# A change to a kernel

A Trainium2 kernel in Tile for eight cores. Each change is traced through the code before it is run; then its result is given, and at the end why.

## The inputs

From the reference program:

~~~python
D_MODEL = 2048
BATCH = 1
SEQ = 256
DEPTH = 1
HEAD_DIM = 128
MIX_WIDTH = D_MODEL
N_HEADS_TOTAL = MIX_WIDTH // HEAD_DIM
N_HEADS_SB = N_HEADS_TOTAL // 2
N_HEADS_DIL = N_HEADS_TOTAL - N_HEADS_SB
SB_WIDTH = N_HEADS_SB * HEAD_DIM
DIL_WIDTH = N_HEADS_DIL * HEAD_DIM
IN_WIDTH = 3 * (SB_WIDTH + DIL_WIDTH)
IN_SPLITS = (SB_WIDTH, 2 * SB_WIDTH, 3 * SB_WIDTH, 3 * SB_WIDTH + DIL_WIDTH, 3 * SB_WIDTH + 2 * DIL_WIDTH)
D_FF = -(-8 * D_MODEL // (3 * 256)) * 256
PLI_DIM = 256
BLOCK = 128
DIL_GROUPS = ((128, 1), (512, 4), (2048, 16))
NUM_BUCKETS = 32
MAX_DISTANCE = 2048
RMS_EPS = 1e-6
kernel_name = "hybrid_stickbreak_dilated_sandwich_trunk"
_first_inputs = setup_float32
_narrow_inputs = setup_float32
~~~

The reference program's inputs, by name, type and shape, before any split over the cores:

~~~text
x: bfloat16 [1, 256, 2048]
p: bfloat16 [1, 1, 256, 256]
ln_mix_pre: bfloat16 [1, 2048]
w_in: bfloat16 [1, 2048, 6144]
ln_head: bfloat16 [1, 2048]
w_out: bfloat16 [1, 2048, 2048]
ln_mix_post: bfloat16 [1, 2048]
rel_bias: bfloat16 [32, 8]
ln_ffn_pre: bfloat16 [1, 2048]
w_gate_up: bfloat16 [1, 2048, 11264]
w_down: bfloat16 [1, 5632, 2048]
ln_ffn_post: bfloat16 [1, 2048]
ln_pli: bfloat16 [1, 2048]
w_pli_gate: bfloat16 [1, 2048, 2048]
w_pli_proj: bfloat16 [1, 256, 2048]
~~~

## The kernel

This version passes the check below.

~~~python
import math
import ml_dtypes
import numpy as np
import concourse.bass as bass
from concourse import mybir
BF = mybir.dt.bfloat16
F16 = mybir.dt.float16
F32 = mybir.dt.float32
ACT = mybir.ActivationFunctionType
ALU = mybir.AluOpType
AX = mybir.AxisListType
ENG = mybir.EngineType
CORES = ("core_a", "core_b", "hbm")
GROUPS = [list(range(8))]
P = 128
KT = 16
EPS = 1e-6
NEG = -1.0e30
HS = 2.0 ** -5
ZS = 1.0 / math.sqrt(128.0)
OUTSTANDING = 3
def input_shard_spec():
    return {
        "w_in": (None, None, "hbm"),
        "ln_head": (None, "hbm"),
        "w_out": (None, "hbm", None),
        "rel_bias": (None, ("core_a", "core_b")),
        "w_down": (None, CORES, None),
        "w_pli_gate": (None, None, CORES),
        "w_pli_proj": (None, None, CORES),
    }
def _bucket(d):
    if d < 16:
        return d
    v = 16 + int(np.float32(np.log(np.float32(d) / np.float32(16))) / np.float32(math.log(2048 / 16)) * np.float32(16))
    return min(v, 31)
def _tables():
    onehot = np.zeros((2, 34, 383), np.float32)
    lnc = np.full((2, 383), NEG, np.float32)
    for j in range(383):
        d = j - 127
        if d > 0:
            lnc[0, j] = 0.0
        if d < 0:
            continue
        c = int(d <= 128) + int(d % 4 == 0) + int(d % 16 == 0)
        onehot[1, _bucket(d), j] = 1.0
        if c:
            lnc[1, j] = math.log(c)
    hi = lnc.astype(ml_dtypes.bfloat16).astype(np.float32)
    onehot[:, 32] = hi
    onehot[:, 33] = lnc - hi
    i = np.arange(P)
    ident = np.eye(P, dtype=np.float32)
    tri = -(i[:, None] >= i[None, :]).astype(np.float32)
    f32 = np.zeros((2, P, 257), np.float32)
    f32[0, :, 0:P] = tri
    f32[0, :, P:2 * P] = -1.0
    f32[0, :, 256] = EPS
    bf = np.zeros((2, P, 2 * P), np.float32)
    bf[:, :, 0:P] = ident[::-1]
    bf[1, :, P:] = ident
    h16 = np.zeros((2, P, P), np.float32)
    h16[1] = math.sqrt(EPS)
    return (onehot.astype(ml_dtypes.bfloat16), f32, bf.astype(ml_dtypes.bfloat16), h16.astype(np.float16),
            ident.astype(ml_dtypes.bfloat16))
def kernel(tc, ins, outs):
    nc = tc.nc
    out = outs[0]
    onehot_np, f32_np, bf_np, h16_np, id_np = _tables()
    onehot_d = nc.inline_tensor(onehot_np, name="c_onehot")
    f32_d = nc.inline_tensor(f32_np, name="c_f32")
    bf_d = nc.inline_tensor(bf_np, name="c_bf")
    h16_d = nc.inline_tensor(h16_np, name="c_h16")
    id_d = nc.inline_tensor(id_np, name="c_id")
    order = tc.manual_schedule(engines={ENG.PE, ENG.Activation, ENG.DVE, ENG.Pool, ENG.SP})
    with (
        tc.sbuf_pool(name="w", bufs=1) as wp,
        tc.sbuf_pool(name="c", bufs=1) as cp,
        tc.sbuf_pool(name="a", bufs=1) as ap,
        tc.psum_pool(name="big", bufs=4) as pb,
        tc.psum_pool(name="sm", bufs=2) as psm,
        tc.psum_pool(name="pz", bufs=2) as pz,
        tc.tile_pool(name="dr", bufs=1, space=bass.MemoryType.DRAM) as dp,
    ):
        def pair(shape, dt, nm):
            return [ap.tile(shape, dt, name=f"{nm}{h}") for h in range(2)]
        ys = pair([P, 8, KT, 16], BF, "ys")
        yr = pair([P, 8, KT, 16], BF, "yr")
        hs = pair([P, KT, 16], BF, "hs")
        hr = pair([P, 8, KT, 16], BF, "hr")
        rs = pair([P, 16], F32, "rs")
        rr = pair([P, 8, 16], F32, "rr")
        zs = ys
        zr = pair([P, 8, KT, 16], BF, "zr")
        us = pair([P, KT, 16], BF, "us")
        ur = pair([P, 8, KT, 16], BF, "ur")
        qs = pair([P, 16], F32, "qs")
        qr = pair([P, 8, 16], F32, "qr")
        os_ = pair([P, 256], BF, "os")
        orr = pair([P, 8, 256], BF, "or")
        shared = [t[:] for t in (*yr, *hr, *rr, *zr, *ur, *qr, *orr)]
        with tc.collective(replica_groups=GROUPS, shared_outs=shared, sems=16) as cc, order:
            sems = iter(cc.sems)
            def allgather(dst, src, pat):
                s = next(sems)
                inc = cc.remote_dma_broadcast_einops(dst[:], src[:], remote_sem=s, repeat=pat)
                cc.wait_inc(s, inc, acquire=[dst[:]])
            def alltoall(dst, src):
                s = next(sems)
                inc = cc.remote_dma_broadcast_einops(
                    dst[:].rearrange("p r k t -> p r (k t)"), src[:].rearrange("p r k t -> p r (k t)"),
                    remote_sem=s, rearrange="R p S f -> S p R f")
                cc.wait_inc(s, inc, acquire=[dst[:]])
            pid = nc.sync.partition_id()
            pid_g = nc.gpsimd.partition_id()
            par = pid & 1
            in_range = "the core index is in range(8)"
            grp = nc.s_assert_within(pid >> 1, 0, 3, skip_runtime_bounds_check_because=in_range)
            par_g = pid_g & 1
            grp_g = nc.s_assert_within(pid_g >> 1, 0, 3, skip_runtime_bounds_check_because=in_range)
            epool = tc.sbuf_pool(name="e", bufs=1)
            ep = epool.__enter__()
            tpool = tc.sbuf_pool(name="te", bufs=2)
            tp = tpool.__enter__()
            bulk = []
            def after(d, e, why):
                tc.add_manual_dep(
                    d.ins, e.ins.name,
                    mybir.DependencyInfo(mybir.DependencyClass.Sync, mybir.DependencyReason.DATA), reason=why)
            def load(o, i, gate=None):
                d = nc.sync.dma_start(out=o, in_=i)
                if gate is not None:
                    after(d, gate, "bulk load behind a send")
                if len(bulk) >= OUTSTANDING:
                    after(d, bulk[-OUTSTANDING], "bulk loads leave room for exchanges")
                bulk.append(d)
            x = ins["x"]
            xt = [ep.tile([P, 2048], BF, name=f"xt{b}") for b in range(2)]
            cid = cp.tile([P, P], BF, name="cid")
            grow = cp.tile([P, P], BF, name="grow")
            nc.gpsimd.memset(grow[:], 0.0)
            relb = cp.tile([34, 2], BF, name="relb")
            nc.gpsimd.memset(relb[32:34, :], 1.0)
            onehot = cp.tile([34, 383], BF, name="onehot")
            nc.scalar.dma_start(out=cid[:], in_=id_d[:, :])
            load(xt[0][:], x[0, 0:P, :])
            identb = cid[:]
            gains = ["ln_mix_pre", "ln_mix_post", "ln_ffn_pre", "ln_ffn_post", "ln_pli"]
            nc.scalar.dma_start(out=relb[0:32, :], in_=ins["rel_bias"][:, :])
            nc.scalar.dma_start(out=grow[0:16, :], in_=ins[gains[0]][0].rearrange("(k p) -> k p", p=P))
            nc.sync.dma_start(out=onehot[:], in_=onehot_d[bass.ds(par, 1), :, :].rearrange("a p n -> (a p) n"))
            cbf = cp.tile([P, 2 * P], BF, name="cbf")
            flip = cbf[:, 0:P]
            identd = cbf[:, P:2 * P]
            nc.gpsimd.dma_start(out=cbf[:], in_=bf_d[bass.ds(par_g, 1), :, :].rearrange("a p n -> (a p) n"))
            ones_1 = cp.tile([P, P], BF, name="ones_1")
            nc.vector.memset(ones_1[:], 1.0)
            ones_h = cp.tile([P, P], BF, name="ones_h")
            nc.vector.memset(ones_h[:], 1.0 / 128)
            ones_d = cp.tile([P, P], BF, name="ones_d")
            nc.vector.memset(ones_d[:], 1.0 / 2048)
            epst = cp.tile([P, 1], F32, name="epst")
            nc.vector.memset(epst[:], EPS)
            lnhs = cp.tile([P, 1], F32, name="lnhs")
            nc.vector.memset(lnhs[:], math.log(HS))
            nc.scalar.preload_act_table_set("natural_log_exp_and_others")
            w_in = ins["w_in"][0].rearrange("(k p) n -> p k n", p=P)
            win = []
            for s in range(3):
                t = ep.tile([P, KT, 256], BF, name=f"win{s}")
                for k in range(2):
                    load(t[:, 8 * k:8 * k + 8, :], w_in[:, 8 * k:8 * k + 8, bass.ds(grp * 256 + s * 1024, 256)])
                win.append(t)
                if s == 0:
                    load(xt[1][:], x[0, P:2 * P, :])
            wout = []
            for s in range(2):
                t = wp.tile([P, 2048], BF, name=f"wout{s}")
                load(t[:], ins["w_out"][0, bass.ds(grp * 256 + s * P, P), :])
                wout.append(t)
            wgu = ins["w_gate_up"][0].rearrange("(k p) n -> p k n", p=P)
            gu_w = []
            for j, n in enumerate((256, 448)):
                gu_w.append((wp.tile([P, KT, n], BF, name=f"wg{j}"), wp.tile([P, KT, n], BF, name=f"wu{j}")))
            def load_gu(j, i, ks=range(4), gate=None):
                c0, n, nch = ((0, 256, 2), (256, 448, 4))[j]
                t = gu_w[j][i]
                st = KT // nch
                for k in ks:
                    if k < nch:
                        load(t[:, st * k:st * k + st, :],
                             wgu[:, st * k:st * k + st, bass.ds(pid * 704 + 5632 * i + c0, n)], gate=gate)
                        gate = None
            load_gu(0, 0)
            load_gu(0, 1)
            def small(shape, dt=F32):
                return psm.tile(shape, dt, name="sm")
            def big(shape, dt=F32):
                return pb.tile(shape, dt, name="big")
            def rsqrt(dst, src, scale=1.0, bias=0.0, eps=None):
                nc.scalar.activation(out=dst, in_=src, func=ACT.Ln, scale=scale, bias=epst[:] if eps is None else eps)
                nc.scalar.activation(out=dst, in_=dst, func=ACT.Exp, scale=-0.5, bias=bias)
            def bck(a, n):
                return a.unsqueeze(2).to_broadcast([P, a.shape[1], n])
            ssx = cp.tile([P, 2, 4], F32, name="ssx")
            rx = cp.tile([P, 2], F32, name="rx")
            dg = [cp.tile([P, 2, P], BF, name=f"dg{b}") for b in range(2)]
            hT = ep.tile([P, KT, 256], F16, name="hT")
            gT = cp.tile([P, P], F32, name="gT")
            gT0 = cp.tile([P, 16], F32, name="gT0")
            def gain(i):
                return gT[:, 16 * i:16 * i + 16]
            bvs = cp.tile([2, 2, 383], BF, name="bvs")
            bvd = dp.tile([2, 2, 512], BF, name="bvd")
            tT = cp.tile([P, 2, 2, 256], BF, name="tT")
            def keep_warm(n):
                ps = big([P, P])
                for i in range(n):
                    nc.tensor.matmul(ps[:], lhsT=ones_1[:], rhs=ones_1[:], start=True, stop=True)
            keep_warm(44)
            bv_ps = small([2, 383])
            nc.tensor.matmul(bv_ps[:], lhsT=relb[:], rhs=onehot[:], start=True, stop=True)
            keep_warm(14)
            junk = [ys[b][:].rearrange("p r k t -> p (r k t)") for b in range(2)]
            nc.scalar.activation(out=junk[0][:, 0:1024], in_=xt[0][:, 0:1024], func=ACT.Square, accum_out=ssx[:, 0, 0:1])
            nc.vector.scalar_tensor_tensor(out=junk[0][:, 1024:2048], in0=xt[0][:, 1024:2048], scalar=1.0,
                                           in1=xt[0][:, 1024:2048], op0=ALU.mult, op1=ALU.mult,
                                           accum_out=ssx[:, 0, 1:2])
            nc.vector.tensor_tensor(out=ssx[:, 0, 2:3], in0=ssx[:, 0, 0:1], in1=ssx[:, 0, 1:2], op=ALU.add)
            nc.scalar.copy(out=bvs[:, 0], in_=bv_ps[:])
            nc.vector.tensor_tensor(out=bvs[:, 1], in0=bv_ps[:], in1=bvs[:, 0], op=ALU.subtract)
            cf32 = cp.tile([P, 257], F32, name="cf32")
            nc.gpsimd.dma_start(out=cf32[:], in_=f32_d[bass.ds(par_g, 1), :, :].rearrange("a p n -> (a p) n"))
            for i, g in enumerate(gains):
                if i:
                    nc.gpsimd.dma_start(out=grow[16 * i:16 * i + 16, :], in_=ins[g][0].rearrange("(k p) -> k p", p=P))
            lnh = ins["ln_head"][0].rearrange("(c p) -> c p", p=P)
            nc.gpsimd.dma_start(out=grow[80:82, :], in_=lnh[bass.ds(grp_g * 2, 2), :])
            tri = cf32[:, 0:P]
            negones = cf32[:, P:2 * P]
            epsh = cf32[:, 256:257]
            ones_s = cp.tile([P, P], F16, name="ones_s")
            nc.gpsimd.dma_start(out=ones_s[:], in_=h16_d[bass.ds(par_g, 1), :, :].rearrange("a p n -> (a p) n"))
            rsqrt(rx[:, 0:1], ssx[:, 0, 2:3], scale=1.0 / 2048, bias=lnhs[:])
            nc.scalar.dma_start(out=bvd[:, :, 0:383], in_=bvs[:])
            gps = small([P, 16], BF)
            nc.tensor.transpose(gps[:], grow[0:16, :], cid[0:16, 0:16])
            nc.vector.tensor_copy(out=gT0[:], in_=gps[:])
            def diag(b):
                nc.vector.tensor_scalar(out=dg[b][:, 0], in0=identb, scalar1=rx[:, b:b + 1], scalar2=None, op0=ALU.mult)
                nc.vector.scalar_tensor_tensor(out=dg[b][:, 1], in0=identb, scalar=rx[:, b:b + 1], in1=dg[b][:, 0],
                                               op0=ALU.mult, op1=ALU.subtract)
            def transpose_x(b, j):
                ps = big([P, 4, P])
                for k in range(4):
                    kt = 4 * j + k
                    for i in range(2):
                        nc.tensor.matmul(ps[:, k, :], lhsT=xt[b][:, kt * P:(kt + 1) * P], rhs=dg[b][:, i],
                                         start=(i == 0), stop=(i == 1))
                if j != 1:
                    nc.vector.tensor_tensor(out=hT[:, 4 * j:4 * j + 4, b * P:(b + 1) * P], in0=ps[:],
                                            in1=bck(gT0[:, 4 * j:4 * j + 4], P), op=ALU.mult)
                else:
                    for k in range(4):
                        kt = 4 * j + k
                        nc.scalar.activation(out=hT[:, kt, b * P:(b + 1) * P], in_=ps[:, k, :], func=ACT.Copy,
                                             scale=gT0[:, kt:kt + 1])
            diag(0)
            for j in range(4):
                transpose_x(0, j)
            bsrc = bvd[0:2, 0:2, 0:256]
            for i in range(2):
                nc.scalar.dma_start(out=tT[:, :, i], in_=bass.AP(tensor=bsrc.tensor, offset=bsrc.offset + 1024 * i,
                                                                 ap=[[1, P], [512, 2], [1, 256]]))
            nc.scalar.activation(out=junk[1], in_=xt[1][:], func=ACT.Square, accum_out=ssx[:, 1, 2:3])
            rsqrt(rx[:, 1:2], ssx[:, 1, 2:3], scale=1.0 / 2048, bias=lnhs[:])
            diag(1)
            xo = ep.tile([32, 2048], BF, name="xo")
            for h in range(2):
                nc.gpsimd.dma_start(out=xo[16 * h:16 * h + 16, :], in_=x[0, bass.ds(pid_g * 16 + h * P, 16), :])
            pt = ep.tile([P, 2, 256], BF, name="pt")
            nc.gpsimd.dma_start(out=pt[:], in_=ins["p"][0, 0].rearrange("(b p) n -> p b n", p=P))
            wpp = wp.tile([P, 2, 256], BF, name="wpp")
            nc.gpsimd.dma_start(out=wpp[:], in_=ins["w_pli_proj"][0].rearrange("(k p) n -> p k n", p=P))
            qkT = [ap.tile([P, 2, 256], F16, name=f"qk{s}") for s in range(2)]
            vt = ap.tile([P, 2, 256], F16, name="vt")
            def proj_qk(s, h, c):
                ps = big([P, P])
                for kt in range(KT):
                    nc.tensor.matmul(ps[:], lhsT=win[s][:, kt, c * P:(c + 1) * P], rhs=hT[:, kt, h * P:(h + 1) * P],
                                     start=(kt == 0), stop=(kt == KT - 1))
                nc.scalar.activation(out=qkT[s][:, c, h * P:(h + 1) * P], in_=ps[:], func=ACT.Copy,
                                     scale=(ZS / HS if s == 0 else 1.0 / HS))
            def proj_v(h):
                ps = big([P, 256])
                for kt in range(KT):
                    nc.tensor.matmul(ps[:], lhsT=hT[:, kt, h * P:(h + 1) * P], rhs=win[2][:, kt, :],
                                     start=(kt == 0), stop=(kt == KT - 1))
                nc.vector.tensor_scalar(out=vt[:, h], in0=ps[:], scalar1=1.0 / HS, scalar2=None, op0=ALU.mult)
            st = {}
            def att_z(h):
                nb = h + 1
                z = pz.tile([P, 2, nb, P], F32, name="z")
                first = True
                for c in range(2):
                    q = qkT[0][:, c, h * P:(h + 1) * P]
                    for kb in range(nb):
                        off = (h - kb) * P
                        nc.tensor.matmul(z[:, c, kb], lhsT=qkT[1][:, c, kb * P:(kb + 1) * P], rhs=q, start=first,
                                         stop=False, skip_group_check=True)
                        first = False
                        for i in range(2):
                            nc.tensor.matmul(z[:, c, kb], lhsT=flip, rhs=tT[:, i, c, off:off + P], start=False,
                                             stop=(i == 1 and kb == nb - 1 and c == 1), skip_group_check=True)
                zq = pz.tile([P, 2, nb, P], F32, name="z")
                first = True
                for c in range(2):
                    nc.tensor.matmul(zq[:, c], lhsT=qkT[0][:, c, h * P:(h + 1) * P], rhs=qkT[1][:, c, 0:nb * P],
                                     start=first, stop=False, skip_group_check=True)
                    first = False
                    for kb in range(nb):
                        off = (h - kb) * P
                        for i in range(2):
                            nc.tensor.matmul(zq[:, c, kb], lhsT=tT[:, i, c, off:off + P], rhs=flip, start=False,
                                             stop=(i == 1 and kb == nb - 1 and c == 1), skip_group_check=True)
                az = tp.tile([P, 2, 2, P], F32, name="az")[:, :, 0:nb]
                nc.scalar.activation(out=az, in_=z[:], func=ACT.Abs)
                nc.scalar.activation(out=az, in_=az, func=ACT.Exp, scale=-1.0)
                nc.scalar.activation(out=az, in_=az, func=ACT.Ln, bias=1.0)
                mx = tp.tile([P, 2], F32, name="mx")
                nc.vector.tensor_reduce(out=mx[:], in_=zq[:].rearrange("p c k t -> p c (k t)"), axis=AX.X, op=ALU.max,
                                        negate=True)
                dm = tp.tile([P, 2, P], BF, name="dm")
                for c in range(2):
                    nc.vector.tensor_scalar(out=dm[:, c], in0=identd, scalar1=mx[:, c:c + 1], scalar2=None,
                                            op0=ALU.mult)
                sp = tp.tile([P, 2, 2, P], F32, name="sp")[:, :, 0:nb]
                nc.vector.scalar_tensor_tensor(out=sp, in0=z[:], scalar=0.0, in1=az, op0=ALU.max, op1=ALU.add)
                st[h] = z, sp, dm
            def att_tri(h, cs=(0, 1)):
                z, sp, dm = st[h]
                nb = h + 1
                for c in cs:
                    for kb in range(nb):
                        nc.tensor.matmul(z[:, c, kb], lhsT=ones_1[:], rhs=dm[:, c], start=False, stop=False,
                                         skip_group_check=True)
                for c in cs:
                    for kb in range(nb):
                        nc.tensor.matmul(z[:, c, kb], lhsT=tri, rhs=sp[:, c, kb], start=False,
                                         stop=(kb == nb - 1 and c == 1), skip_group_check=True)
                    if nb == 2:
                        nc.tensor.matmul(z[:, c, 0], lhsT=negones, rhs=sp[:, c, 1], start=False, stop=(c == 1),
                                         skip_group_check=True)
            def att_exp(h):
                z, sp, dm = st[h]
                nb = h + 1
                a = tp.tile([P, 2, 2, P], F16, name="asb")[:, :, 0:nb]
                nc.scalar.activation(out=a, in_=z[:], func=ACT.Exp)
                st[h] = a
            def att_pv(h):
                a = st[h]
                nb = h + 1
                o_ps = small([P, 2, 2, P])
                for c in range(2):
                    for kb in range(nb):
                        nc.tensor.matmul(o_ps[:, 0, c], lhsT=vt[:, kb, c * P:(c + 1) * P], rhs=a[:, c, kb],
                                         start=(kb == 0), stop=(kb == nb - 1))
                for kb in range(nb):
                    nc.tensor.matmul(o_ps[:, 1], lhsT=ones_s[:], rhs=a[:, :, kb], start=(kb == 0), stop=(kb == nb - 1))
                sq = tp.tile([P, 2, 2, P], BF, name="hsq")
                nc.scalar.activation(out=sq[:], in_=o_ps[:], func=ACT.Square)
                st[h] = o_ps, sq
            oT = [ap.tile([P, 2, P], BF, name=f"oT{h}") for h in range(2)]
            def att_norm(h):
                o_ps, sq = st[h]
                ms = small([P, 2, P])
                for i in range(2):
                    nc.tensor.matmul(ms[:], lhsT=ones_h[:], rhs=sq[:, i], start=(i == 0), stop=(i == 1))
                r = tp.tile([P, 2, P], F32, name="hr_")
                rsqrt(r[:], ms[:], eps=epsh)
                for c in range(2):
                    nc.vector.scalar_tensor_tensor(out=oT[h][:, c], in0=o_ps[:, 0, c], scalar=gT[:, 80 + c:81 + c],
                                                   in1=r[:, c], op0=ALU.mult, op1=ALU.mult)
            def out_proj(h):
                for j in range(4):
                    ps = big([P, 4, P])
                    for k in range(4):
                        kt = 4 * j + k
                        for s in range(2):
                            nc.tensor.matmul(ps[:, k, :], lhsT=wout[s][:, kt * P:(kt + 1) * P], rhs=oT[h][:, s],
                                             start=(s == 0), stop=(s == 1))
                    dst = ys[h][:, :, 4 * j:4 * j + 4, :].rearrange("p r k t -> p k r t")
                    src = ps[:].rearrange("p k (r t) -> p k r t", r=8)
                    if j % 2:
                        nc.scalar.copy(out=dst, in_=src)
                    else:
                        nc.vector.tensor_copy(out=dst, in_=src)
                alltoall(yr[h], ys[h])
                sent["y", h] = cc.last_trigger
            sent = {}
            x2 = [ap.tile([P, KT, 16], F32, name=f"x2_{h}") for h in range(2)]
            xoT = ap.tile([P, 2, KT, 16], F32, name="xoT")
            gg = cp.tile([P, KT], F32, name="gg")
            xg = ap.tile([P, 2, KT, 16], F32, name="xg")
            def gains_t():
                gps = small([P, P], BF)
                nc.tensor.transpose(gps[:], grow[:], identb)
                nc.vector.tensor_copy(out=gT[:], in_=gps[:])
            def residual():
                nc.vector.tensor_tensor(out=gg[:], in0=gain(1), in1=gain(2), op=ALU.mult)
                xo_ps = small([P, KT, 32], BF)
                for kt in range(KT):
                    nc.tensor.transpose(xo_ps[:, kt, :], xo[:, kt * P:(kt + 1) * P], cid[0:32, 0:32])
                nc.vector.tensor_copy(out=xoT[:].rearrange("p h k t -> p k h t"),
                                      in_=xo_ps[:].rearrange("p k (h t) -> p k h t", h=2))
                for h in range(2):
                    nc.gpsimd.tensor_tensor(out=xg[:, h], in0=xoT[:, h], in1=bck(gain(2), 16), op=ALU.mult)
            hp = ap.tile([P, 2, 256], F32, name="hp")
            def pli_proj():
                p_ps = small([P, 2, 2, P], BF)
                for b in range(2):
                    for k in range(2):
                        nc.tensor.transpose(p_ps[:, k, b, :], pt[:, b, k * P:(k + 1) * P], identb)
                pT_ = ap.tile([P, 2, 2, P], BF, name="pT")
                nc.vector.tensor_copy(out=pT_[:], in_=p_ps[:])
                for c in range(2):
                    ps = small([P, 256])
                    for k in range(2):
                        nc.tensor.matmul(ps[:], lhsT=wpp[:, k, c * P:(c + 1) * P],
                                         rhs=pT_[:, k].rearrange("p b t -> p (b t)"), start=(k == 0), stop=(k == 1))
                    nc.vector.tensor_copy(out=hp[:, c], in_=ps[:])
            def bcr(r):
                return r.unsqueeze(1).to_broadcast([P, KT, 16])
            def stat(src):
                sq = cpool_t([P, KT, 16], BF, "csq")
                nc.scalar.activation(out=sq[:], in_=src, func=ACT.Square)
                ms = small([P, 16])
                for kt in range(KT):
                    nc.tensor.matmul(ms[:], lhsT=ones_d[:], rhs=sq[:, kt, :], start=(kt == 0), stop=(kt == KT - 1))
                return ms
            ctp = tc.sbuf_pool(name="ct", bufs=2)
            ctp_ = ctp.__enter__()
            def cpool_t(shape, dt, nm):
                return ctp_.tile(shape, dt, name=nm)
            def fold(rv):
                ps = pz.tile([P, KT, 16], F32, name="z")
                for r_ in range(8):
                    nc.tensor.matmul(ps[:], lhsT=identb, rhs=rv[:, r_], start=(r_ == 0), stop=(r_ == 7))
                return ps
            ch = {}
            def chain1_fold(h):
                ps = fold(yr[h])
                sq = cpool_t([P, KT, 16], BF, "csq")
                nc.scalar.activation(out=sq[:], in_=ps[:], func=ACT.Square)
                yh = cpool_t([P, KT, 16], F32, "yh")
                nc.vector.tensor_tensor(out=yh[:], in0=ps[:], in1=bck(gg[:], 16), op=ALU.mult)
                yg = cpool_t([P, KT, 16], F32, "yg")
                nc.vector.tensor_tensor(out=yg[:], in0=ps[:], in1=bck(gain(1), 16), op=ALU.mult)
                ch[h] = sq, yh, yg
            def chain1_a(h):
                sq, yh, yg = ch[h]
                ms = small([P, 16])
                for kt in range(KT):
                    nc.tensor.matmul(ms[:], lhsT=ones_d[:], rhs=sq[:, kt, :], start=(kt == 0), stop=(kt == KT - 1))
                r = cpool_t([P, 16], F32, "cr")
                rsqrt(r[:], ms[:])
                nc.vector.tensor_tensor(out=yh[:], in0=yh[:], in1=bcr(r[:]), op=ALU.mult)
                nc.vector.tensor_tensor(out=hs[h][:], in0=yh[:], in1=xg[:, h], op=ALU.add)
                allgather(hr[h], hs[h], "R p k t -> S p R k t")
                sent["h", h] = cc.last_trigger
                nc.vector.tensor_tensor(out=yg[:], in0=yg[:], in1=bcr(r[:]), op=ALU.mult)
                nc.vector.tensor_tensor(out=x2[h][:], in0=yg[:], in1=xoT[:, h], op=ALU.add)
            def chain1_b(h):
                ms = stat(x2[h][:])
                rsqrt(rs[h][:], ms[:])
                allgather(rr[h], rs[h], "R p t -> S p R t")
            def chain2(h):
                ps, sq, yg = z_ps[h]
                ms = small([P, 16])
                for kt in range(KT):
                    nc.tensor.matmul(ms[:], lhsT=ones_d[:], rhs=sq[:, kt, :], start=(kt == 0), stop=(kt == KT - 1))
                r = cpool_t([P, 16], F32, "cr")
                rsqrt(r[:], ms[:])
                nc.vector.tensor_tensor(out=yg[:], in0=yg[:], in1=bcr(r[:]), op=ALU.mult)
                nc.vector.tensor_tensor(out=us[h][:], in0=yg[:], in1=x2[h][:], op=ALU.add)
                allgather(ur[h], us[h], "R p k t -> S p R k t")
            def chain2_b(h):
                ms = stat(us[h][:])
                rsqrt(qs[h][:], ms[:])
                allgather(qr[h], qs[h], "R p t -> S p R t")
            for c in range(2):
                proj_qk(0, 0, c)
            for c in range(2):
                proj_qk(1, 0, c)
            att_z(0)
            proj_v(0)
            att_tri(0)
            att_exp(0)
            gains_t()
            transpose_x(1, 0)
            transpose_x(1, 1)
            att_pv(0)
            transpose_x(1, 2)
            transpose_x(1, 3)
            att_norm(0)
            proj_qk(0, 1, 0)
            residual()
            out_proj(0)
            load_gu(1, 0, gate=sent["y", 0])
            proj_qk(0, 1, 1)
            proj_qk(1, 1, 0)
            pli_proj()
            proj_qk(1, 1, 1)
            chain1_fold(0)
            att_z(1)
            chain1_a(0)
            load_gu(1, 1, gate=sent["h", 0])
            proj_v(1)
            att_tri(1)
            att_exp(1)
            fT = [ap.tile([P, 6, P], BF, name=f"fT{h}") for h in range(2)]
            def ffn_mix():
                nc.scalar.copy(out=wmx[:, :, 0:64], in_=gu_w[1][0][:, :, 384:448])
                nc.vector.tensor_copy(out=wmx[:, :, 64:128], in_=gu_w[1][1][:, :, 384:448])
            def up_tiles(j):
                tg, tu = gu_w[min(j, 1)]
                if j < 2:
                    return [(tg, 0), (tg, P), (tu, 0), (tu, P)]
                return [(tg, 256), (tu, 256), (wmx, 0)]
            up_ps = {}
            def ffn_up(h, j, tiles=None):
                if (h, j) not in up_ps:
                    up_ps[h, j] = big([P, 4, P])
                ps = up_ps[h, j]
                for i, (t, c0) in enumerate(up_tiles(j)):
                    if tiles is not None and i not in tiles:
                        continue
                    for kt in range(KT):
                        nc.tensor.matmul(ps[:, i, :], lhsT=t[:, kt, c0:c0 + P], rhs=hr[h][:, :, kt, :],
                                         start=(kt == 0), stop=(kt == KT - 1))
                return ps
            def ffn_act(h, j, ps):
                r2 = rr[h][:].rearrange("p r t -> p (r t)")
                def act(gv, uv, dst, n, np_, up0):
                    def r2b(p0):
                        return r2[p0:p0 + np_].unsqueeze(1).to_broadcast([np_, n, P])
                    g1 = tp.tile([P, 2, P], F32, name="g1")[0:np_, 0:n]
                    nc.vector.tensor_tensor(out=g1, in0=gv, in1=r2b(0), op=ALU.mult)
                    s1 = tp.tile([P, 2, P], F32, name="s1")[0:np_, 0:n]
                    nc.scalar.activation(out=s1, in_=g1, func=ACT.Exp, scale=-1.0)
                    u1 = tp.tile([P, 2, P], F32, name="u1")[0:np_, 0:n]
                    nc.vector.tensor_tensor(out=u1, in0=uv, in1=r2b(up0), op=ALU.mult)
                    nc.vector.tensor_tensor(out=u1, in0=u1, in1=g1, op=ALU.mult)
                    nc.scalar.activation(out=s1, in_=s1, func=ACT.Ln, bias=1.0)
                    nc.scalar.activation(out=s1, in_=s1, func=ACT.Exp, scale=-1.0)
                    nc.vector.tensor_tensor(out=dst, in0=s1, in1=u1, op=ALU.mult)
                if j < 2:
                    act(ps[:, 0:2], ps[:, 2:4], fT[h][:, 2 * j:2 * j + 2, :], 2, P, 0)
                else:
                    act(ps[:, 0:1], ps[:, 1:2], fT[h][:, 4:5, :], 1, P, 0)
                    act(ps[0:64, 2:3], ps[64:128, 2:3], fT[h][0:64, 5:6, :], 1, 64, 64)
            def ffn_down(h, j):
                ps = big([P, 4, P])
                for k in range(4):
                    kt = 4 * j + k
                    for c in range(6):
                        nc.tensor.matmul(ps[:, k, :], lhsT=wd[:, c, kt * P:(kt + 1) * P], rhs=fT[h][:, c, :],
                                         start=(c == 0), stop=(c == 5))
                for i in range(2):
                    dst = zs[h][:, :, 4 * j + 2 * i:4 * j + 2 * i + 2, :].rearrange("p r k t -> p k r t")
                    src = ps[:, 2 * i:2 * i + 2].rearrange("p k (r t) -> p k r t", r=8)
                    if i:
                        nc.scalar.copy(out=dst, in_=src)
                    else:
                        nc.vector.tensor_copy(out=dst, in_=src)
            def swap_z(h, k0, k1):
                s_ = next(sems)
                dst = zr[h][:, :, k0:k1, :]
                inc = cc.remote_dma_broadcast_einops(
                    dst.rearrange("p r k t -> p r (k t)"), zs[h][:, :, k0:k1, :].rearrange("p r k t -> p r (k t)"),
                    remote_sem=s_, rearrange="R p S f -> S p R f")
                cc.wait_inc(s_, inc, acquire=[dst])
            z_ps = {}
            def z_fold(h, k0, k1):
                if h not in z_ps:
                    z_ps[h] = pz.tile([P, KT, 16], F32, name="z"), tp.tile([P, KT, 16], BF, name="csq"), \
                        tp.tile([P, KT, 16], F32, name="yg")
                ps, sq, yg = z_ps[h]
                for r_ in range(8):
                    nc.tensor.matmul(ps[:, k0:k1], lhsT=identb, rhs=zr[h][:, r_, k0:k1], start=(r_ == 0), stop=(r_ == 7))
                nc.scalar.activation(out=sq[:, k0:k1], in_=ps[:, k0:k1], func=ACT.Square)
                nc.vector.tensor_tensor(out=yg[:, k0:k1], in0=ps[:, k0:k1], in1=bck(gT[:, 48 + k0:48 + k1], 16),
                                        op=ALU.mult)
            def pli_gain(q):
                nc.vector.tensor_tensor(out=wpg[:, 4 * q:4 * q + 4, :], in0=wpg[:, 4 * q:4 * q + 4, :],
                                        in1=bck(gT[:, 64 + 4 * q:68 + 4 * q], 256), op=ALU.mult)
            def pli_mm(h, cs, t=None):
                if t is None:
                    xs = tp.tile([P, 2, 8, 16], BF, name="xs")
                    nc.gpsimd.tensor_copy(out=xs[:].rearrange("p k r t -> p r k t"),
                                          in_=ur[h][:, :, bass.ds(pid_g * 2, 2), :])
                    th = tp.tile([P, 2, P], F32, name="th")
                    o1 = tp.tile([P, 2, P], BF, name="o1")
                    t = xs, th, o1, {}
                for c in cs:
                    g_ps = t[3][c] = big([P, P])
                    for kt in range(KT):
                        nc.tensor.matmul(g_ps[:], lhsT=wpg[:, kt, c * P:(c + 1) * P], rhs=ur[h][:, :, kt, :],
                                         start=(kt == 0), stop=(kt == KT - 1))
                return t
            def pli_sig(h, t, c):
                xs, th, o1, g_ps = t
                thc = th[:, c]
                nc.vector.tensor_tensor(out=thc, in0=g_ps[c][:], in1=qr[h][:].rearrange("p r t -> p (r t)"),
                                        op=ALU.mult)
                nc.scalar.activation(out=thc, in_=thc, func=ACT.Exp, scale=-1.0)
                nc.scalar.activation(out=thc, in_=thc, func=ACT.Ln, bias=1.0)
                nc.scalar.activation(out=thc, in_=thc, func=ACT.Exp, scale=-1.0)
                nc.vector.tensor_tensor(out=o1[:, c], in0=hp[:, c, h * P:(h + 1) * P], in1=thc, op=ALU.mult)
            def pli_fin(h, t, cs, dst):
                xs, th, o1, _ = t
                o_ps = small([P, len(cs), P])
                for i, c in enumerate(cs):
                    nc.tensor.matmul(o_ps[:, i, :], lhsT=xs[:, c].rearrange("p r t -> p (r t)"), rhs=identb,
                                     start=True, stop=False)
                    nc.tensor.matmul(o_ps[:, i, :], lhsT=o1[:, c, :], rhs=identb, start=False, stop=True)
                lo, hi = cs[0] * P, (cs[-1] + 1) * P
                nc.vector.tensor_copy(out=os_[h][:, lo:hi], in_=o_ps[:].rearrange("p c t -> p (c t)"))
                s_ = next(sems)
                inc = cc.remote_dma_broadcast_einops(dst, os_[h][:, lo:hi], remote_sem=s_, repeat="R p c -> S p R c")
                cc.wait_inc(s_, inc, acquire=[dst])
            att_pv(1)
            ffn_up(0, 0, [0])
            att_norm(1)
            ffn_up(0, 0, [1])
            out_proj(1)
            ffn_up(0, 0, [2])
            chain1_b(0)
            ctp.__exit__(None, None, None)
            tpool.__exit__(None, None, None)
            epool.__exit__(None, None, None)
            lpool = tc.sbuf_pool(name="l", bufs=1, reuse_waits="tile")
            lp = lpool.__enter__()
            tpool = tc.sbuf_pool(name="tl", bufs=2, reuse_waits="tile")
            tp = tpool.__enter__()
            ctp_ = tp
            wd = lp.tile([P, 6, 2048], BF, name="wd")
            for h in range(2):
                nc.vector.memset(fT[h][64:128, 5, :], 0.0)
            nc.vector.memset(wd[64:128, 5, :], 0.0)
            wdn = ins["w_down"][0]
            wpg = lp.tile([P, KT, 256], BF, name="wpg")
            wpgd = ins["w_pli_gate"][0].rearrange("(k p) n -> p k n", p=P)
            def load_late(gate):
                for k in range(5):
                    load(wd[:, k, :], wdn[k * P:(k + 1) * P, :], gate if k == 0 else None)
                load(wd[0:64, 5, :], wdn[640:704, :])
                for k in range(2):
                    load(wpg[:, 8 * k:8 * k + 8, :], wpgd[:, 8 * k:8 * k + 8, :])
            wmx = lp.tile([P, KT, P], BF, name="wmx")
            ffn_up(0, 0, [3])
            ffn_act(0, 0, up_ps[0, 0])
            ffn_up(0, 1, [0])
            chain1_fold(1)
            ffn_up(0, 1, [1])
            chain1_a(1)
            load_late(sent["h", 1])
            ffn_up(0, 1, [2, 3])
            ffn_mix()
            chain1_b(1)
            ffn_act(0, 1, up_ps[0, 1])
            g = ffn_up(0, 2)
            ffn_act(0, 2, g)
            for j in range(2):
                g = ffn_up(1, j)
                ffn_act(1, j, g)
            g = ffn_up(1, 2)
            ffn_act(1, 2, g)
            for q in range(4):
                pli_gain(q)
                ffn_down(0, q)
            swap_z(0, 0, 16)
            ffn_down(1, 0)
            ffn_down(1, 1)
            swap_z(1, 0, 8)
            z_fold(0, 0, 16)
            ffn_down(1, 2)
            chain2(0)
            ffn_down(1, 3)
            swap_z(1, 8, 16)
            z_fold(1, 0, 8)
            chain2_b(0)
            keep_warm(8)
            z_fold(1, 8, 16)
            keep_warm(5)
            chain2(1)
            g0 = pli_mm(0, [0, 1])
            chain2_b(1)
            pli_sig(0, g0, 0)
            pli_sig(0, g0, 1)
            pli_fin(0, g0, [0, 1], orr[0][:])
            g1 = pli_mm(1, [0])
            pli_mm(1, [1], g1)
            pli_sig(1, g1, 0)
            pli_sig(1, g1, 1)
            pli_fin(1, g1, [0], orr[1][:, :, 0:P])
            pli_fin(1, g1, [1], orr[1][:, :, P:256])
            for h in range(2):
                nc.sync.dma_start(out=out[0, h * P:(h + 1) * P, :], in_=orr[h][:].rearrange("p r c -> p (r c)"))
            tpool.__exit__(None, None, None)
            lpool.__exit__(None, None, None)
~~~

## The check

Each version is built for the chip and then run in the instruction-level simulator with its race detector on. The run must end, and the outputs must be finite and agree with the reference within bounds. A version can fail by a data race, a semaphore race, a deadlock, NaN or inf, wrong values, a read of memory that it has not written, or a refusal by the build. The simulator fills memory that was never written with NaN and refuses most reads of bytes that still belong to an earlier tile. Tile gives a tile its slot at its first write; tiles of one tag take their slots in the order in which the code first writes them, while other ready work may be reordered; a deadlock over slots is found when the kernel is built.

## Change 1, to the kernel above

~~~diff
--- before.py
+++ after.py
@@ -112,11 +112,8 @@
                     dst[:].rearrange("p r k t -> p r (k t)"), src[:].rearrange("p r k t -> p r (k t)"),
                     remote_sem=s, rearrange="R p S f -> S p R f")
                 cc.wait_inc(s, inc, acquire=[dst[:]])
-            pid = nc.sync.partition_id()
             pid_g = nc.gpsimd.partition_id()
-            par = pid & 1
             in_range = "the core index is in range(8)"
-            grp = nc.s_assert_within(pid >> 1, 0, 3, skip_runtime_bounds_check_because=in_range)
             par_g = pid_g & 1
             grp_g = nc.s_assert_within(pid_g >> 1, 0, 3, skip_runtime_bounds_check_because=in_range)
             epool = tc.sbuf_pool(name="e", bufs=1)
@@ -145,6 +142,9 @@
             onehot = cp.tile([34, 383], BF, name="onehot")
             nc.scalar.dma_start(out=cid[:], in_=id_d[:, :])
             load(xt[0][:], x[0, 0:P, :])
+            pid = nc.sync.partition_id()
+            par = pid & 1
+            grp = nc.s_assert_within(pid >> 1, 0, 3, skip_runtime_bounds_check_because=in_range)
             identb = cid[:]
             gains = ["ln_mix_pre", "ln_mix_post", "ln_ffn_pre", "ln_ffn_post", "ln_pli"]
             nc.scalar.dma_start(out=relb[0:32, :], in_=ins["rel_bias"][:, :])
@@ -166,19 +166,14 @@
             nc.vector.memset(lnhs[:], math.log(HS))
             nc.scalar.preload_act_table_set("natural_log_exp_and_others")
             w_in = ins["w_in"][0].rearrange("(k p) n -> p k n", p=P)
-            win = []
-            for s in range(3):
-                t = ep.tile([P, KT, 256], BF, name=f"win{s}")
+            win = [ep.tile([P, KT, 256], BF, name=f"win{i}") for i in range(3)]
+            wout = [wp.tile([P, 2048], BF, name=f"wout{i}") for i in range(2)]
+            def load_in(i):
                 for k in range(2):
-                    load(t[:, 8 * k:8 * k + 8, :], w_in[:, 8 * k:8 * k + 8, bass.ds(grp * 256 + s * 1024, 256)])
-                win.append(t)
-                if s == 0:
-                    load(xt[1][:], x[0, P:2 * P, :])
-            wout = []
-            for s in range(2):
-                t = wp.tile([P, 2048], BF, name=f"wout{s}")
-                load(t[:], ins["w_out"][0, bass.ds(grp * 256 + s * P, P), :])
-                wout.append(t)
+                    load(win[i][:, 8 * k:8 * k + 8, :],
+                         w_in[:, 8 * k:8 * k + 8, bass.ds(grp * 256 + i * 1024, 256)])
+            load_in(0)
+            load(xt[1][:], x[0, P:2 * P, :])
             wgu = ins["w_gate_up"][0].rearrange("(k p) n -> p k n", p=P)
             gu_w = []
             for j, n in enumerate((256, 448)):
@@ -192,8 +187,6 @@
                         load(t[:, st * k:st * k + st, :],
                              wgu[:, st * k:st * k + st, bass.ds(pid * 704 + 5632 * i + c0, n)], gate=gate)
                         gate = None
-            load_gu(0, 0)
-            load_gu(0, 1)
             def small(shape, dt=F32):
                 return psm.tile(shape, dt, name="sm")
             def big(shape, dt=F32):
@@ -218,10 +211,10 @@
                 ps = big([P, P])
                 for i in range(n):
                     nc.tensor.matmul(ps[:], lhsT=ones_1[:], rhs=ones_1[:], start=True, stop=True)
-            keep_warm(44)
+            keep_warm(30)
             bv_ps = small([2, 383])
             nc.tensor.matmul(bv_ps[:], lhsT=relb[:], rhs=onehot[:], start=True, stop=True)
-            keep_warm(14)
+            keep_warm(16)
             junk = [ys[b][:].rearrange("p r k t -> p (r k t)") for b in range(2)]
             nc.scalar.activation(out=junk[0][:, 0:1024], in_=xt[0][:, 0:1024], func=ACT.Square, accum_out=ssx[:, 0, 0:1])
             nc.vector.scalar_tensor_tensor(out=junk[0][:, 1024:2048], in0=xt[0][:, 1024:2048], scalar=1.0,
@@ -230,6 +223,17 @@
             nc.vector.tensor_tensor(out=ssx[:, 0, 2:3], in0=ssx[:, 0, 0:1], in1=ssx[:, 0, 1:2], op=ALU.add)
             nc.scalar.copy(out=bvs[:, 0], in_=bv_ps[:])
             nc.vector.tensor_tensor(out=bvs[:, 1], in0=bv_ps[:], in1=bvs[:, 0], op=ALU.subtract)
+            nc.sync.dma_start(out=bvd[:, :, 0:383], in_=bvs[:])
+            load_in(1)
+            bsrc = bvd[0:2, 0:2, 0:256]
+            for i in range(2):
+                nc.sync.dma_start(out=tT[:, :, i], in_=bass.AP(tensor=bsrc.tensor, offset=bsrc.offset + 1024 * i,
+                                                               ap=[[1, P], [512, 2], [1, 256]]))
+            load_in(2)
+            for i in range(2):
+                load(wout[i][:], ins["w_out"][0, bass.ds(grp * 256 + i * P, P), :])
+            load_gu(0, 0)
+            load_gu(0, 1)
             cf32 = cp.tile([P, 257], F32, name="cf32")
             nc.gpsimd.dma_start(out=cf32[:], in_=f32_d[bass.ds(par_g, 1), :, :].rearrange("a p n -> (a p) n"))
             for i, g in enumerate(gains):
@@ -243,7 +247,6 @@
             ones_s = cp.tile([P, P], F16, name="ones_s")
             nc.gpsimd.dma_start(out=ones_s[:], in_=h16_d[bass.ds(par_g, 1), :, :].rearrange("a p n -> (a p) n"))
             rsqrt(rx[:, 0:1], ssx[:, 0, 2:3], scale=1.0 / 2048, bias=lnhs[:])
-            nc.scalar.dma_start(out=bvd[:, :, 0:383], in_=bvs[:])
             gps = small([P, 16], BF)
             nc.tensor.transpose(gps[:], grow[0:16, :], cid[0:16, 0:16])
             nc.vector.tensor_copy(out=gT0[:], in_=gps[:])
@@ -269,10 +272,6 @@
             diag(0)
             for j in range(4):
                 transpose_x(0, j)
-            bsrc = bvd[0:2, 0:2, 0:256]
-            for i in range(2):
-                nc.scalar.dma_start(out=tT[:, :, i], in_=bass.AP(tensor=bsrc.tensor, offset=bsrc.offset + 1024 * i,
-                                                                 ap=[[1, P], [512, 2], [1, 256]]))
             nc.scalar.activation(out=junk[1], in_=xt[1][:], func=ACT.Square, accum_out=ssx[:, 1, 2:3])
             rsqrt(rx[:, 1:2], ssx[:, 1, 2:3], scale=1.0 / 2048, bias=lnhs[:])
             diag(1)
@@ -324,10 +323,15 @@
                         for i in range(2):
                             nc.tensor.matmul(zq[:, c, kb], lhsT=tT[:, i, c, off:off + P], rhs=flip, start=False,
                                              stop=(i == 1 and kb == nb - 1 and c == 1), skip_group_check=True)
+                st[h] = z, zq
+            def att_sp(h):
+                z, zq = st[h]
+                nb = h + 1
                 az = tp.tile([P, 2, 2, P], F32, name="az")[:, :, 0:nb]
                 nc.scalar.activation(out=az, in_=z[:], func=ACT.Abs)
                 nc.scalar.activation(out=az, in_=az, func=ACT.Exp, scale=-1.0)
                 nc.scalar.activation(out=az, in_=az, func=ACT.Ln, bias=1.0)
+                sp = tp.tile([P, 2, 2, P], F32, name="sp")[:, :, 0:nb]
                 mx = tp.tile([P, 2], F32, name="mx")
                 nc.vector.tensor_reduce(out=mx[:], in_=zq[:].rearrange("p c k t -> p c (k t)"), axis=AX.X, op=ALU.max,
                                         negate=True)
@@ -335,7 +339,6 @@
                 for c in range(2):
                     nc.vector.tensor_scalar(out=dm[:, c], in0=identd, scalar1=mx[:, c:c + 1], scalar2=None,
                                             op0=ALU.mult)
-                sp = tp.tile([P, 2, 2, P], F32, name="sp")[:, :, 0:nb]
                 nc.vector.scalar_tensor_tensor(out=sp, in0=z[:], scalar=0.0, in1=az, op0=ALU.max, op1=ALU.add)
                 st[h] = z, sp, dm
             def att_tri(h, cs=(0, 1)):
@@ -424,6 +427,9 @@
                         nc.tensor.transpose(p_ps[:, k, b, :], pt[:, b, k * P:(k + 1) * P], identb)
                 pT_ = ap.tile([P, 2, 2, P], BF, name="pT")
                 nc.vector.tensor_copy(out=pT_[:], in_=p_ps[:])
+                st["p"] = pT_
+            def pli_proj2():
+                pT_ = st["p"]
                 for c in range(2):
                     ps = small([P, 256])
                     for k in range(2):
@@ -456,10 +462,9 @@
                 yh = cpool_t([P, KT, 16], F32, "yh")
                 nc.vector.tensor_tensor(out=yh[:], in0=ps[:], in1=bck(gg[:], 16), op=ALU.mult)
                 yg = cpool_t([P, KT, 16], F32, "yg")
-                nc.vector.tensor_tensor(out=yg[:], in0=ps[:], in1=bck(gain(1), 16), op=ALU.mult)
-                ch[h] = sq, yh, yg
+                ch[h] = ps, sq, yh, yg
             def chain1_a(h):
-                sq, yh, yg = ch[h]
+                ps, sq, yh, yg = ch[h]
                 ms = small([P, 16])
                 for kt in range(KT):
                     nc.tensor.matmul(ms[:], lhsT=ones_d[:], rhs=sq[:, kt, :], start=(kt == 0), stop=(kt == KT - 1))
@@ -469,6 +474,7 @@
                 nc.vector.tensor_tensor(out=hs[h][:], in0=yh[:], in1=xg[:, h], op=ALU.add)
                 allgather(hr[h], hs[h], "R p k t -> S p R k t")
                 sent["h", h] = cc.last_trigger
+                nc.vector.tensor_tensor(out=yg[:], in0=ps[:], in1=bck(gain(1), 16), op=ALU.mult)
                 nc.vector.tensor_tensor(out=yg[:], in0=yg[:], in1=bcr(r[:]), op=ALU.mult)
                 nc.vector.tensor_tensor(out=x2[h][:], in0=yg[:], in1=xoT[:, h], op=ALU.add)
             def chain1_b(h):
@@ -494,6 +500,7 @@
             for c in range(2):
                 proj_qk(1, 0, c)
             att_z(0)
+            att_sp(0)
             proj_v(0)
             att_tri(0)
             att_exp(0)
@@ -509,16 +516,18 @@
             out_proj(0)
             load_gu(1, 0, gate=sent["y", 0])
             proj_qk(0, 1, 1)
+            pli_proj()
             proj_qk(1, 1, 0)
-            pli_proj()
             proj_qk(1, 1, 1)
             chain1_fold(0)
             att_z(1)
             chain1_a(0)
+            att_sp(1)
             load_gu(1, 1, gate=sent["h", 0])
             proj_v(1)
             att_tri(1)
             att_exp(1)
+            pli_proj2()
             fT = [ap.tile([P, 6, P], BF, name=f"fT{h}") for h in range(2)]
             def ffn_mix():
                 nc.scalar.copy(out=wmx[:, :, 0:64], in_=gu_w[1][0][:, :, 384:448])
@@ -661,24 +670,26 @@
             wmx = lp.tile([P, KT, P], BF, name="wmx")
             ffn_up(0, 0, [3])
             ffn_act(0, 0, up_ps[0, 0])
+            load_late(sent["y", 1])
             ffn_up(0, 1, [0])
             chain1_fold(1)
             ffn_up(0, 1, [1])
             chain1_a(1)
-            load_late(sent["h", 1])
             ffn_up(0, 1, [2, 3])
+            ffn_act(0, 1, up_ps[0, 1])
             ffn_mix()
+            g = ffn_up(0, 2, [0, 1])
             chain1_b(1)
-            ffn_act(0, 1, up_ps[0, 1])
-            g = ffn_up(0, 2)
+            g = ffn_up(0, 2, [2])
             ffn_act(0, 2, g)
             for j in range(2):
                 g = ffn_up(1, j)
                 ffn_act(1, j, g)
+                pli_gain(2 * j)
+                pli_gain(2 * j + 1)
             g = ffn_up(1, 2)
             ffn_act(1, 2, g)
             for q in range(4):
-                pli_gain(q)
                 ffn_down(0, q)
             swap_z(0, 0, 16)
             ffn_down(1, 0)
@@ -689,17 +700,18 @@
             chain2(0)
             ffn_down(1, 3)
             swap_z(1, 8, 16)
+            chain2_b(0)
             z_fold(1, 0, 8)
-            chain2_b(0)
-            keep_warm(8)
+            g0 = pli_mm(0, [0, 1])
+            pli_sig(0, g0, 0)
+            pli_sig(0, g0, 1)
             z_fold(1, 8, 16)
             keep_warm(5)
             chain2(1)
-            g0 = pli_mm(0, [0, 1])
+            pli_fin(0, g0, [0, 1], orr[0][:])
+            keep_warm(16)
             chain2_b(1)
-            pli_sig(0, g0, 0)
-            pli_sig(0, g0, 1)
-            pli_fin(0, g0, [0, 1], orr[0][:])
+            keep_warm(8)
             g1 = pli_mm(1, [0])
             pli_mm(1, [1], g1)
             pli_sig(1, g1, 0)
~~~

### Trace

1. The hunks in order.
 - `pid`, `par` and `grp` are computed on SP after `load(xt[0][:], ...)`.
 - `load_in(i)` replaces the loop over `win`, and the `wout` loads move to a later loop of their own. Shapes and names are kept, and the `load_gu(0, ...)` calls move later.
 - `keep_warm` counts change from 44 and 14 to 30 and 16 (tag `big`).
 - The `bvd` store and the two `tT` loads move from the ACT queue to SP, among the weight loads.
 - `att_z` is split: the part from `az` to `dm` becomes `att_sp`. `st[h]` holds `z, zq` in between.
 - `pli_proj` is split, with `pT_` passed through `st["p"]`.
 - `chain1_fold` no longer writes `yg` and returns `ps` as well. `chain1_a` writes `yg` from `ps` after the allgather (tag `z`, pool `pz`).
 - The call order changes: `att_sp(1)` after `chain1_a(0)`, `pli_proj2` after `att_exp(1)`, `load_late` gated on `sent["y", 1]`, `ffn_up(0, 2)` split, `pli_gain` earlier, and the tail reordered.

2. The SP registers. The first use of `par` is the `onehot` load, and the first use of `grp` is `load_in(0)`. Both come after the moved lines, and `in_range` is still defined earlier. `load_gu` uses `pid` later still. Closed.

3. Can the `bvd` store on SP block something that its own source needs? `bvs` needs `bv_ps`, which needs `relb` (ACT queue and Pool) and `onehot` (SP, issued earlier). On DVE and ACT the work before `bvs` reads `xt[0]`, loaded first on SP. Nothing ahead of `bvs` needs `win1` or later loads, so SP waits only for work that can finish. The `tT` loads read DRAM that the store writes. The Trainium skill's page on DMA says that one queue does not order a write and a later read, so a semaphore must. `bsrc` is taken from the tile `bvd` and `bsrc.tensor` names it, so Tile's access history sees the pair. The offsets are unchanged: 1024*i, and the largest index 1024 + 127 + 512 + 255 = 1918 is below 2048. Closed.

4. The loads. `load_in` covers k = 0, 1 for each of i = 0, 1, 2, so every column of `win` is written before `proj_qk` and `proj_v`. `wout[0]` and `wout[1]` are both loaded. `load` chains each entry to the one three back, all earlier on SP. No cycle appears there.

5. The tag `z` has `bufs=2` in `pz`. Its users, in first-write order, are z(0), zq(0), the fold `ps` of half 0, z(1), zq(1), the fold of half 1, then the two `z_ps` tiles. For h = 1 the shape [128, 2, 2, 128] in fp32 is 2 KiB, one bank. The fold's [128, 16, 16] in fp32 is 1 KiB, padded to a bank. With `big` 4 and `sm` 2, the eight banks are all used, and by its `bufs=2` `pz` has exactly two slots.

6. Releases for half 0: zq(0) is last read by `tensor_reduce` in `att_sp(0)`, and z(0) by the Exp in `att_exp(0)`. Both run well before `chain1_fold(0)`. So the fold `ps` takes one slot and one remains free.

7. Who reads the fold `ps`, and how late? In `chain1_fold(0)`: the Square, and `nc.vector.tensor_tensor(out=yh[:], in0=ps[:], ...)`. Formerly the `yg` product there was the last reader, so the slot came free before anything in `chain1_a`. Now the last reader is in `chain1_a`: `nc.vector.tensor_tensor(out=yg[:], in0=ps[:], in1=bck(gain(1), 16), op=ALU.mult)`, below the allgather.

8. The calls run `chain1_fold(0)`, `att_z(1)`, `chain1_a(0)`, `att_sp(1)`. In `att_z(1)`, z(1) takes the second slot at its first matmul. Then `zq = pz.tile([P, 2, nb, P], F32, name="z")` needs a slot at its first matmul. The slots hold the fold `ps` (slot A) and z(1) (slot B).

9. Can slot B come free first? z(1) is read by `att_sp(1)`, accumulated into by `att_tri(1)` and read by `att_exp(1)`. `att_tri(1)` needs `dm`, which is made from zq(1) itself. So slot B cannot be released before zq(1) is written.

10. Can slot A come free first? Its last reader is the `yg` product on DVE. Before it on DVE, in code order, stands `tensor_tensor(out=yh[:], in0=yh[:], in1=bcr(r[:]), ...)`. It needs `r`, which `rsqrt(r[:], ms[:])` makes from `ms`. The 16 matmuls into `ms` are on PE and are written in `chain1_a(0)`, after the zq(1) matmuls.

11. Could an engine run these out of code order? `tc.manual_schedule(engines={ENG.PE, ENG.Activation, ENG.DVE, ENG.Pool, ENG.SP})` is entered as `order` around the body, and it names both PE and DVE. Under it PE meets the zq(1) matmuls before `ms`, and DVE meets the `yh` product before the `yg` product. The cycle is then: zq(1) waits for slot A; slot A waits for `yg` on DVE; `yg` stands behind `yh`; `yh` waits for `r`; `r` waits for `ms` on PE; `ms` stands behind zq(1). The `yg` product alone has no data dependence on `r`, so only free reordering of DVE or PE would break the cycle, and the schedule setting excludes both.

12. Did the earlier version close this? There all three readers of `ps` ran inside `chain1_fold(0)`, and they need only the fold matmuls, `gg` and `gT`. Slot A was freed without `ms`, and zq(1) proceeded. The new position of one product removes that.

13. The remaining places. `st["p"]` is written in `pli_proj` before `pli_proj2` reads it, and its key does not collide with 0 or 1. `st[h] = z, zq` is unpacked by `att_sp` and replaced by `z, sp, dm` before `att_tri`. In `chain1_fold(1)` no second `z` tile is taken before `chain1_a(1)`, so that half has no such cycle. `load_late` loads `wpg` before `pli_gain`, and q = 0 to 3 are all covered by 2*j and 2*j + 1. In the tail, tag `csq` goes z_fold(0), chain2_b(0), z_fold(1), chain2_b(1) with two slots. The third needs the first, which `chain2(0)` has already read. The two `g_ps` tiles of `pli_mm(0)` are read by `pli_sig(0)` before the later `big` tiles come round. `next(sems)` is still called 16 times: 2 + 2 + 2 + 3 + 2 + 2 + 3.

14. Weighing. The only fault found is the slot cycle on tag `z` at `att_z(1)`. It depends on no timing, since both engines follow the code's order, and slots are settled at the build, so it is met before any value is computed. The forecast is a deadlock over the two `pz` slots.

Verdict before the run: it deadlocks (chance of passing: 5 in 100).

### Result

The version deadlocked.

~~~text
concourse.bass_interp.DeadlockException: Deadlock detected!
Tile z_710 (needed by I-711, InstMatmult from kernel.py::318) is waiting for a slot of tag 'z' (without tag= or offset=, a tile's tag is its name) of pool 'pz' (bufs=2); all of that tag's slots are held by z_683, z_697.
If the tiles on a line above must be live at the same time, raise bufs= for their tag or give some of them another tag.
Core 0, ins I-712, InstMatmult from kernel.py::324 deadlocked waiting for instruction I-711, InstMatmult from kernel.py::318 to start in instruction I-712
Core 0, ins I-713, InstMatmult from kernel.py::324 deadlocked waiting for instruction I-711, InstMatmult from kernel.py::318 to start in instruction I-713
Core 0, ins I-713, InstMatmult from kernel.py::324 deadlocked waiting for instruction I-712, InstMatmult from kernel.py::324 to start in instruction I-713
Core 0, ins I-714, InstMatmult from kernel.py::324 deadlocked waiting for instruction I-713, InstMatmult from kernel.py::324 to start in instruction I-714
Core 0, ins I-716, InstMatmult from kernel.py::318 deadlocked waiting for instruction I-711, InstMatmult from kernel.py::318 to start in instruction I-716
Core 0, ins I-716, InstMatmult from kernel.py::318 deadlocked waiting for instruction I-713, InstMatmult from kernels/tile_own_6
~~~

## Trying a fix

Steps 7 to 11 found this fault. z_710 is zq(1), first written by I-711 (kernel.py::318); by allocation order the holders z_683 and z_697 are half 0's fold `ps` and z(1). The repair must make the last read of `ps` independent of `ms`, as in `chain1_fold`.

~~~diff
--- before.py
+++ after.py
@@ -463,7 +463,8 @@
                 nc.vector.tensor_tensor(out=yh[:], in0=ps[:], in1=bck(gg[:], 16), op=ALU.mult)
                 yg = cpool_t([P, KT, 16], F32, "yg")
-                ch[h] = ps, sq, yh, yg
+                nc.vector.tensor_tensor(out=yg[:], in0=ps[:], in1=bck(gain(1), 16), op=ALU.mult)
+                ch[h] = sq, yh, yg
             def chain1_a(h):
-                ps, sq, yh, yg = ch[h]
+                sq, yh, yg = ch[h]
                 ms = small([P, 16])
                 for kt in range(KT):
@@ -475,5 +476,4 @@
                 allgather(hr[h], hs[h], "R p k t -> S p R k t")
                 sent["h", h] = cc.last_trigger
-                nc.vector.tensor_tensor(out=yg[:], in0=ps[:], in1=bck(gain(1), 16), op=ALU.mult)
                 nc.vector.tensor_tensor(out=yg[:], in0=yg[:], in1=bcr(r[:]), op=ALU.mult)
                 nc.vector.tensor_tensor(out=x2[h][:], in0=yg[:], in1=xoT[:, h], op=ALU.add)
~~~

All three readers of the fold `ps` again precede the wait for `r`, so its slot comes free without `ms` and zq(1) can start. The product gives `yg` the same values, and no tile or semaphore is added. The risk is a second fault hidden by the build's stop, in the moved SP loads or the reordered tail. Recounting `sm`, `big`, `csq` and `z` there shows no cycle, so passing is likely. Chance of passing: 90 in 100.

The patched version passed the check.

The patched version passed the check, though it was not run on a chip. The patch cures the cycle by taking back one moved product. It gives up the delay of that product past the `hs` allgather, in half 1 too, where step 13 finds no cycle. The try says that the repair must make the last read of `ps` independent of `ms`; that is too strict. Calling `att_z(1)` after `chain1_a(0)` would put the `ms` matmuls ahead of zq(1) on PE, and the late read could stay below the allgather. Placing the `yg` product at the top of `chain1_a`, before the `yh` product, would also free the slot without `ms`. Neither was run. The run passed the moved SP loads and the reordered tail only together with the rest; it tested no hunk alone.

## Why change 1 failed

The rule is that a slot comes free only after the last use of its tile, and that under the manual schedule each engine keeps the code's order. So, where no other slot of the tag can come free, a tile's last use must not stand behind work that itself follows the first write of the tile waiting for its slot. The two slots come from `bufs=2` of `pz`, the order from the code. Before the change, all three readers of `ps` stood in `chain1_fold`, and none needed `ms`.

On a chip. The build stops while the instructions are being ordered, so no program exists and nothing reaches a chip.

The trace in hindsight. The forecast was right. Steps 7 to 11 decided it, and they hold: the late `yg` read keeps the fold's slot, z(1) cannot be freed before zq(1), and `ms` stands behind zq(1) on PE.

Step 11 rests on what `tc.manual_schedule` does to PE and DVE, which no printed line defines; the deadlock bears that reading out, and so does the pass once the read stood in `chain1_fold` again. The order of the `bvd` store and `tT` loads in step 3 rests on Tile's tracking. The failing build did not test it, but the patched version passed with those lines unchanged.

To carry over. When the last read of a tile is moved later under a manual schedule, list the tiles of its tag first written between the old and new place, and check against `bufs` whether any needs that slot before work the moved read stands behind.
